# A change to a kernel

A Trainium2 kernel in Tile for eight cores. Each change is traced through the code before it is run; then its result is given, and at the end why.

## The inputs

From the reference program:

~~~python
D_MODEL = 1024
BATCH = 1
SEQ = 512
DEPTH = 1
N_POOL_GROUPS = 4
POOL_GROUP_DIM = 128
POOL_WIDTH = N_POOL_GROUPS * POOL_GROUP_DIM
POOL_WINDOWS = (2, 4, 8, 16)
ATT_HEADS = 4
ATT_QK_DIM = 64
ATT_V_DIM = 2 * ATT_QK_DIM
ATT_QK_WIDTH = ATT_HEADS * 2 * ATT_QK_DIM
ATT_WIDTH = ATT_HEADS * ATT_V_DIM
Q_BLOCK = 128
REC_HEADS = 4
REC_K_DIM = 128
REC_V_DIM = 128
REC_K_WIDTH = REC_HEADS * REC_K_DIM
REC_WIDTH = REC_HEADS * REC_V_DIM
REC_CHUNK = 64
N_BRANCHES = 3
FFN_HIDDEN = ((math.ceil(8 * D_MODEL / 3) + 255) // 256) * 256
NORM_EPS = 1e-6
IN_SIZES = (
    POOL_WIDTH,
    ATT_QK_WIDTH, ATT_QK_WIDTH, ATT_WIDTH,
    REC_K_WIDTH, REC_K_WIDTH, REC_K_WIDTH,
    REC_WIDTH, REC_WIDTH,
    N_BRANCHES * D_MODEL,
)
IN_COLS = (POOL_WIDTH + 2 * ATT_QK_WIDTH + ATT_WIDTH + 3 * REC_K_WIDTH
           + 2 * REC_WIDTH + N_BRANCHES * D_MODEL)
kernel_name = "hybrid_pool_diffattn_hgrn2_encoder"
_drawn_inputs = setup_float32
def setup_float32(seed: int = 0) -> dict:
    key = jax.random.key(0)
    ks = jax.random.split(key, 21)
    f32 = jnp.float32
    nrm = lambda k, shape: jax.random.normal(k, shape, f32)
    return {
        "x": nrm(ks[0], (BATCH, SEQ, D_MODEL)),
        "norm1_g": 1.0 + 0.02 * nrm(ks[1], (DEPTH, D_MODEL)),
        "w_in": nrm(ks[2], (DEPTH, D_MODEL, IN_COLS)) * D_MODEL ** -0.5,
        "pool_w": nrm(ks[3], (DEPTH, N_POOL_GROUPS, POOL_GROUP_DIM, POOL_GROUP_DIM)) * POOL_GROUP_DIM ** -0.5,
        "pool_scale": 1.0 + 0.1 * nrm(ks[4], (DEPTH, POOL_WIDTH)),
        "lam_q1": 0.1 * nrm(ks[5], (DEPTH, ATT_QK_DIM)),
        "lam_k1": 0.1 * nrm(ks[6], (DEPTH, ATT_QK_DIM)),
        "lam_q2": 0.1 * nrm(ks[7], (DEPTH, ATT_QK_DIM)),
        "lam_k2": 0.1 * nrm(ks[8], (DEPTH, ATT_QK_DIM)),
        "diff_norm_g": 1.0 + 0.02 * nrm(ks[9], (DEPTH, ATT_V_DIM)),
        "hgrn_lb": 0.5 * nrm(ks[10], (2, DEPTH, REC_K_WIDTH)),
        "hgrn_norm_g": 1.0 + 0.02 * nrm(ks[11], (DEPTH, REC_V_DIM)),
        "w_up_pool": nrm(ks[12], (DEPTH, POOL_WIDTH, D_MODEL)) * POOL_WIDTH ** -0.5,
        "w_up_attn": nrm(ks[13], (DEPTH, ATT_WIDTH, D_MODEL)) * ATT_WIDTH ** -0.5,
        "w_up_rec": nrm(ks[14], (DEPTH, REC_WIDTH, D_MODEL)) * REC_WIDTH ** -0.5,
        "w_out": nrm(ks[15], (DEPTH, D_MODEL, D_MODEL)) * D_MODEL ** -0.5,
        "norm2_g": 1.0 + 0.02 * nrm(ks[16], (DEPTH, D_MODEL)),
        "w_ffn_in": nrm(ks[17], (DEPTH, D_MODEL, 2 * FFN_HIDDEN)) * D_MODEL ** -0.5,
        "w_ffn_out": nrm(ks[18], (DEPTH, FFN_HIDDEN, D_MODEL)) * FFN_HIDDEN ** -0.5,
        "final_norm_g": 1.0 + 0.02 * nrm(ks[19], (D_MODEL,)),
    }
def setup_float32(seed=0):
    import zlib
    import numpy as np
    out = dict(_drawn_inputs(seed))
    spreads = {}
    factors = {'lam_q1': 64.0,
     'lam_k2': 3.634,
     'diff_norm_g': 6.507,
     'hgrn_norm_g': 22.987,
     'norm2_g': 4.542,
     'final_norm_g': 8.061,
     'pool_scale': 3.42}
    for name, (base, spread) in spreads.items():
        noise = np.random.default_rng([zlib.crc32(name.encode()), seed]).standard_normal(out[name].shape)
        drawn = base * np.exp(spread * noise) if base else spread * noise
        out[name] = __import__('jax').numpy.asarray(drawn.astype(out[name].dtype))
    for name, factor in factors.items():
        out[name] = (out[name] * factor).astype(out[name].dtype)
    return out
def setup_inputs():
    return {k: jnp.asarray(v).astype(jnp.bfloat16) for k, v in setup_float32(0).items()}
~~~

## The kernel

This version passes the check below. Parts that the changes do not touch are left out, as marked.

~~~python
import ml_dtypes
import numpy as np
from concourse import mybir
import concourse.bass as bass
A = mybir.AluOpType
AF = mybir.ActivationFunctionType
AX = mybir.AxisListType
BF = mybir.dt.bfloat16
F32 = mybir.dt.float32
U16 = mybir.dt.uint16
ds = bass.ds
NOSYNC = mybir.DependencyInfo(mybir.DependencyClass.NoSync, mybir.DependencyReason.DATA)
EPS = 1e-6
LEVELS = (1, 2, 4, 8, 16)
def input_shard_spec():
    return {}
def _bf(a):
    return np.ascontiguousarray(np.asarray(a, dtype=np.float32).astype(ml_dtypes.bfloat16))
def _tables():
    eye = np.eye(128, dtype=np.float32)
    q = np.arange(128)[:, None]
    toep = np.abs(q - (np.arange(896)[None, :] - 384)) - 256.0
# ... lines 23 to 29 left out
        hi = np.clip(t + w // 2 - 1, 0, 511)
# ... lines 31 to 50 left out
def kernel(tc, ins, outs):
    nc = tc.nc
    V, S, G, T, Y = nc.vector, nc.scalar, nc.gpsimd, nc.tensor, nc.sync
    out = outs[0][0]
    GROUPS = [list(range(8))]
# ... lines 56 to 60 left out
    NSH = shared_np.shape[1]
# ... lines 62 to 64 left out
    pid = Y.partition_id()
# ... lines 66 to 68 left out
    with tc.sbuf_pool(name="sb", bufs=1) as sb, tc.psum_pool(name="ps", bufs=1) as pp:
        def ST(name, shape, d=BF, **k):
            return sb.tile(shape, d, name=name, **k)
        def PT(tag, bufs, shape=(128, 512), d=F32):
            return pp.tile(list(shape), d, name=tag, tag=tag, bufs=bufs)
        act_prev, act_cur, act_set = [], [], []
        def act(*a, **k):
            i = S.activation(*a, **k)
            for p in act_set:
                tc.add_manual_dep(i.ins, p.ins.name, NOSYNC, reason="table phase")
            act_cur.append(i)
            return i
        def table(name):
            p = S.preload_act_table_set(name)
            for i in act_cur or act_set:
                tc.add_manual_dep(p.ins, i.ins.name, NOSYNC, reason="table phase")
            act_cur.clear()
            act_set[:] = [p]
        tp = lambda shape=(128, 512), d=F32: PT("tp", 2, shape, d)
# ... lines 88 to 95 left out
        S.dma_start(out=shr[:, 0:384], in_=shared_d[:, 0:384])
        S.dma_start(out=vec[0:8, :], in_=ins["norm1_g"][0].rearrange("(k p) -> k p", p=128))
        ident, flip, ones, mdiag = (shr[:, 128 * n:128 * n + 128] for n in range(4))
# ... lines 99 to 107 left out
        Y.dma_start(out=w_f[:], in_=w_in[:, :, ds(2560 + sd * 512 + hd * 128, 128)])
        Y.dma_start(out=w_q[:], in_=w_in[:, :, ds(2048 + hd * 128, 128)])
        Y.dma_start(out=shr[:, 384:NSH], in_=shared_d[:, 384:NSH])
        masks = ST("masks", [128, len(LEVELS), 128], U16)
        Y.dma_start(out=masks[:].rearrange("p l c -> p (l c)"), in_=masks_d[:, :])
        Y.dma_start(out=w_qk[:, :, 0:64], in_=w_in[:, :, ds(512 + pid * 64, 64)])
        Y.dma_start(out=w_qk[:, :, 64:128], in_=w_in[:, :, ds(1024 + pid * 64, 64)])
        Y.dma_start(out=vec[8:16, :], in_=ins["norm2_g"][0].rearrange("(k p) -> k p", p=128))
        Y.dma_start(out=vec[17:18, :], in_=ins["diff_norm_g"][0:1, :])
        Y.dma_start(out=vec[18:19, :], in_=ins["hgrn_norm_g"][0:1, :])
        Y.dma_start(out=vec[16:17, :], in_=ins["pool_scale"][0:1, ds(hd * 128, 128)])
        Y.dma_start(out=w_viu[:, :, 0:128], in_=w_in[:, :, ds(1536 + hd * 128, 128)])
        Y.dma_start(out=w_viu[:, :, 128:256], in_=w_in[:, :, ds(3584 + hd * 128, 128)])
        Y.dma_start(out=w_viu[:, :, 256:320], in_=w_in[:, :, ds(pid * 64, 64)])
        Y.dma_start(out=pcr[:], in_=percore_d[ds(pid, 1), :, :].rearrange("a p c -> (a p) c"))
        lamv = ST("lamv", [128, 4, 64])
        def lam(n):
            k = ("lam_q1", "lam_k1", "lam_q2", "lam_k2")[n]
            Y.dma_start(out=lamv[:, n, :], in_=ins[k][0:1, :].broadcast_to([128, 64]))
        lam(0)
        Y.dma_start(out=w_g[:], in_=w_in[:, :, ds(4096 + hd * 128, 128)])
        lam(1)
        pw = ST("pw", [128, 128])
# ... lines 131 to 133 left out
        w_up = ST("w_up", [128, 3, 4, 1024])
        Y.dma_start(out=pw[64:128, :], in_=ins["pool_w"][0].rearrange("g c d -> (g c) d")[ds(pid * 64, 64), :])
        Y.dma_start(out=w_gt[:, :, 0:256], in_=w_in[:, :, ds(4608 + pid * 256, 256)])
        lam(2)
        jdr = Y.snap((pid // 4) * 512 + sd * 256 + (hd % 2) * 128)
        Y.dma_start(out=w_gt[:, :, 256:384], in_=w_in[:, :, ds(6656 + jdr, 128)])
        lam(3)
        Y.dma_start(out=x_own[0:32, :], in_=x[ds(pid * 32, 32), :])
        small = {
            1: lambda: Y.dma_start(out=x_own[32:64, :], in_=x[ds(480 - pid * 32, 32), :]),
            0: lambda: Y.dma_start(out=mod16[:], in_=mod16_d[:, :]),
            2: lambda: Y.dma_start(out=gfin[:], in_=ins["final_norm_g"].rearrange("(b i) -> b i", i=256).unsqueeze(0).broadcast_to([32, 4, 256])),
        }
        def load_up(n, k):
            Y.dma_start(out=w_up[:, n], in_=ins[k][0].rearrange("(h p) c -> p h c", p=128))
            small[n]()
# ... lines 150 to 152 left out
        w_fi = ST("w_fi", [128, 8, 704])
        w_fo = ST("w_fo", [128, 3, 1024])
        wo_r = ins["w_out"][0].rearrange("(k p) c -> p k c", p=128)
        wfo_d = ins["w_ffn_out"][0]
        def load_out(qs, rcv=None, c=0):
            for q in qs:
                if rcv is not None:
                    G.tensor_copy(w_out[0:1, 2 * q, 0:1], rcv[0:1, 0, c:c + 1])
                Y.dma_start(out=w_out[:, 2 * q:2 * q + 2], in_=wo_r[:, 2 * q:2 * q + 2, :])
        load_out((0, 1))
        def load_fi(n, rcv, u):
            G.tensor_copy(w_fi[0:1, 4 * n, 352 * u:352 * u + 1], rcv[0:1, 0, 0:1])
            Y.dma_start(out=w_fi[:, 4 * n:4 * n + 4, 352 * u:352 * u + 352],
                        in_=w_ffi[:, 4 * n:4 * n + 4, ds(2816 * u + pid * 352, 352)])
        def load_fo(rcv):
            G.tensor_copy(w_fo[32:33, 0::2, 0:1], rcv[32:33, 0:2, 0:1])
            Y.dma_start(out=w_fo[:, 0:2, :], in_=wfo_d[ds(pid * 352, 256), :].rearrange("(k p) c -> p k c", p=128))
            Y.dma_start(out=w_fo[32:128, 2, :], in_=wfo_d[ds(pid * 352 + 256, 96), :])
        mhalf = ST("mhalf", [128, 1], F32)
        G.memset(mhalf[:], -0.5)
        phalf = ST("phalf", [128, 1], F32)
        G.memset(phalf[:], 0.5)
        epsc = ST("epsc", [128, 1], F32)
        G.memset(epsc[:], EPS)
        att = ST("att", [128, 4, 128])
        V.memset(att[:], 0.0)
        snd_g = [ST(f"snd_g{i}", [128, 8, 128 - 64 * i]) for i in range(2)]
        rcv_g = [ST(f"rcv_g{i}", [128, 8, 128 - 64 * i]) for i in range(2)]
        snd_a = ST("snd_a", [128, 8, 64])
        rcv_a = ST("rcv_a", [128, 8, 64])
        snd_b = ST("snd_b", [128, 8, 96])
        rcv_b = ST("rcv_b", [128, 8, 96])
        snd_c = ST("snd_c", [128, 8, 64])
        rcv_c = ST("rcv_c", [128, 8, 64])
        h2s = [ST(f"h2s{i}", [128, w]) for i, w in enumerate((128, 128, 256))]
        h2r = [ST(f"h2r{i}", [128, 8, w]) for i, w in enumerate((128, 128, 256))]
        fr = [ST(f"fr{i}", [128, 1024]) for i in range(4)]
        os_ = [ST(f"os{i}", [128, 256]) for i in range(2)]
        or_ = [ST(f"or{i}", [128, 8, 256]) for i in range(2)]
        shared_outs = [t[:] for t in (*rcv_g, rcv_a, rcv_b, rcv_c, *h2r, *fr, *or_)]
        with tc.collective(replica_groups=GROUPS, shared_outs=shared_outs, sems=24) as cc:
            sems = list(cc.sems)
            def send(dst, src, **k):
                dst, src = (t if isinstance(t, bass.AP) else t[:] for t in (dst, src))
                sem = sems.pop(0)
                inc = cc.remote_dma_broadcast_einops(dst, src, remote_sem=sem, **k)
                cc.wait_inc(sem, inc, acquire=[dst])
            wz = ST("wz", [128, 512])
# ... lines 201 to 206 left out
            V.memset(x_own[64:128, :], 0.0)
            G.memset(w_fo[0:32, 2, :], 0.0)
            pwm = mm()
            def warm(n, after=None, ps=None):
                for _ in range(n):
                    i = T.matmul((ps or pwm)[:], wz[:, 0:128], wz[:], start=True, stop=True)
                    if after is not None:
                        tc.add_manual_dep(i.ins, after.ins.name, NOSYNC, reason="PE order")
                return i
            table("exp_and_others")
            hT = ST("hT", [128, 8, 512])
            hT2 = ST("hT2", [128, 8, 512])
# ... lines 219 to 228 left out
            def squares(i):
                c = 512 if i < 2 else 640
                act(junk[:, 0:c], xt[i][:, 0:c], AF.Square, scale=1.0 / 32, accum_out=sa[i][:])
                V.tensor_tensor_reduce(junkf[:, 0:1024 - c], xt[i][:, c:1024], xt[i][:, c:1024], 1.0 / 1024, EPS,
                                       A.mult, A.add, ss[i][:])
            def stat(i):
                V.tensor_tensor(ss[i][:], ss[i][:], sa[i][:], op=A.add)
                G.tensor_tensor(rs[i][:], ss[i][:], mhalf[:], op=A.pow)
                if i < 2:
                    G.tensor_tensor(dgs[i][:], perm[:], rs[i][:].broadcast_to([128, 128]), op=A.mult)
            KG = (((0, 1, 2, 3), (4,), (5, 6, 7)), ((0, 1, 2, 3), (4,), (5, 6, 7)))
            def trans(i):
                pr_, ii = i // 2, i % 2
                for n, ks in enumerate(KG[pr_]):
                    if ii == 0:
                        mk = (tp, tp, rc) if pr_ == 0 else (rc, mm, lambda s_, d: PT("pz", 1, s_, d))
                        pts[pr_, n] = mk[n]((128, len(ks), 256), BF)
                    for k in ks:
                        T.transpose(pts[pr_, n][:, k - ks[0], 128 * ii:128 * ii + 128],
                                    xt[i][:, k * 128:k * 128 + 128], perm[:])
            def evac(pr_, kg, e):
                o = hT[:, kg, 256 * pr_:256 * pr_ + 256]
                n = [kg in ks for ks in KG[pr_]].index(True)
                p = pts[pr_, n][:, kg - KG[pr_][n][0]]
                if e is V:
                    V.tensor_scalar(o, p, g1[:, kg:kg + 1], None, op0=A.mult)
                else:
                    S.mul(o, p, g1[:, kg:kg + 1])
            def spread(i):
                if i == 0:
                    pts["bc"] = tp()
                return T.matmul(pts["bc"][:, 128 * i:128 * i + 128], ones, dgs[i][:], start=True, stop=True)
            def proj(ps, w, cols, pos=slice(0, 512), src=hT2, ks=(0, 5, 1, 6, 2, 7, 3, 4), after=None):
                for k in ks:
                    i = T.matmul(ps, w[:, k, cols], src[:, k, pos], start=(k == ks[0]), stop=(k == ks[-1]))
                    if after is not None:
                        follow(i, after)
            ET = mybir.EngineType
            with tc.manual_schedule(engines={ET.PE, ET.Activation, ET.DVE}):
# ... lines 268 to 277 left out
                trans(1)
                warm(3)
                for k in range(2):
                    evac(0, k, V)
# ... lines 282 to 290 left out
                stat(2)
                warm(1)
                evac(1, 0, V)
                stat(3)
# ... lines 295 to 303 left out
                fk = (0, 5, 1, 6, 2, 3, 7, 4)
                proj(pf[:, 0:256], w_f, slice(0, 128), slice(0, 256), src=hT, ks=fk)
                S.copy(rsb[:, 0:256], pts["bc"][:, 0:256])
                proj(pf[:, 256:512], w_f, slice(0, 128), slice(256, 512), src=hT, ks=fk)
                spread(2)
                lsp = spread(3)
                S.copy(rsb[:, 256:512], pts["bc"][:, 256:512])
                def hk(e, ks, *cs):
                    for c in cs:
                        for k in ks:
                            e.tensor_tensor(hT2[:, k, c], hT[:, k, c], rsb[:, c], op=A.mult)
                ha, hb, hall = slice(0, 256), slice(256, 512), slice(0, 512)
                pfs = ST("pfs", [128, 512], F32, tag="junkf")
                hk(G, (7, 3), ha, hb)
                hk(G, (4,), hall)
                hk(V, (0, 5, 1, 6), ha)
                V.tensor_tensor(pfs[:], pf[:], rsb[:], op=A.mult)
                hk(V, (0, 5, 1, 6), hb)
            def follow(a, b):
                tc.add_manual_dep(a.ins, b.ins.name, NOSYNC, reason="PE order")
            def slots(dst, lo, width):
                d = dst[:, :, lo:lo + width]
                return (d[:, :, 0:32], slice(0, 256)), (d[:, ::-1, 32:64], slice(256, 512))
            a2a = "R p S f -> S p R f"
            th = ST("th", [128, 512], F32, tag="th")
            f = ST("f", [128, 512], F32)
            K = ST("K", [128, 512])
            Q = ST("Q", [128, 512])
            qraw = ST("qraw", [128, 512])
            comp = ST("comp", [128, 128])
            a2 = ST("a2", [128, 2, 128])
            a4 = ST("a4", [128, 2, 256])
            viu = ST("viu", [128, 4, 320])
            pT = ST("pT", [128, 4, 512])
            vps, sps, pes, rts, kup, rcs = {}, {}, {}, {}, {}, {}
            def gate_mm(n, ps, ks=(0, 5, 1, 6, 2, 7, 3, 4)):
                for k in ks:
                    T.matmul(ps[:], w_gt[:, k, 128 * n:128 * n + 128], hT2[:, k, :], start=(k == 0), stop=(k == 4))
            def compact(kt, qt):
                ps = rc((128, 128))
                for b in range(16):
                    j, q = b // 4, b % 4
                    T.matmul(ps[32 * q:32 * q + 32, 32 * j:32 * j + 32], kt[:, 32 * b:32 * b + 32],
                             qt[:, 32 * b:32 * b + 32], start=True, stop=True, tile_position=(0, 32 * q))
                return ps
            def viu_mm(i, ks):
                if i not in vps:
                    vps[i] = PT("pz", 1, (128, 320))
                for k in ks:
                    T.matmul(vps[i][:], hT2[:, k, 128 * i:128 * i + 128], w_viu[:, k, :], start=(k == 0), stop=(k == 7))
                if 7 in ks:
                    S.copy(viu[:, i, :], vps[i][:])
            def score(i):
                sps[i] = mm()
                T.matmul(sps[i][:], qT[:, 128 * i:128 * i + 128], kT[:], start=True, stop=True)
            def softmax(i):
                ps = sps[i]
                nmx = ST(f"nmx{i}", [128, 1], F32)
                V.tensor_tensor_reduce(ps[:], ps[:], toep[:, 384 - 128 * i:896 - 128 * i], -1.0, 3.0e38,
                                       A.add, A.min, nmx[:])
                pes[i] = ST(f"pe{i}", [128, 512])
                rts[i] = ST(f"l{i}", [128, 1], F32)
                act(pes[i][:], ps[:], AF.Exp, bias=nmx[:], scale=-1.0, accum_out=rts[i][:])
            def recip(i):
                rcs[i] = ST(f"r{i}", [128, 1], F32)
                V.reciprocal(rcs[i][:], rts[i][:])
            def normal(i):
                V.tensor_scalar(pes[i][:], pes[i][:], rcs[i][:], None, op0=A.mult)
            def ptrans(i, e):
                pt = tp((128, 4, 128), BF)
                for k in range(4):
                    T.transpose(pt[:, k], pes[i][:, 128 * k:128 * k + 128], ident)
                e(pT[:, :, 128 * i:128 * i + 128], pt[:])
            def level(m):
# ... lines 378 to 423 left out
            def copies(m):
                for q in range(4):
                    i = G.tensor_copy(att[32 * q:32 * q + 32, :, 32 * q:32 * q + 32],
                                      comp[32 * q:32 * q + 32, :].rearrange("p (j t) -> p j t", t=32))
                    follow(i, kup[64])
            def total(m):
                tv = tots[m][:].rearrange("p (n h) -> p n h", h=2)
                tots[2 * m] = ST(f"tot{m}", [128, 256 // m], F32)
                V.tensor_tensor(tots[2 * m][:], tv[:, :, 0], tv[:, :, 1], op=A.mult)
            with tc.manual_schedule(engines={ET.PE, ET.Activation, ET.DVE, ET.Pool}):
# ... lines 434 to 505 left out
                ptrans(3, V.tensor_copy)
                lp = ST("lp", [128, 2, 64], F32)
                V.tensor_tensor(lp[:], lamv[:, 0::2], lamv[:, 1::2], op=A.mult)
                ls = ST("ls", [128, 2], F32)
                V.tensor_reduce(ls[:], lp[:], axis=AX.X, op=A.add)
            def gate_out(n, ps):
                for d, p in slots(snd_g[n // 2], 64 * (n % 2), 64):
                    act(d, ps[:, p].rearrange("e (s i) -> e s i", i=32), AF.Tanh, scale=0.5)
                if n > 0:
                    send(rcv_g[n - 1], snd_g[n - 1], rearrange=a2a)
                if n == 1:
                    load_out((2,), snd_g[0], 64)
                if n == 2:
                    load_out((3,), snd_g[1])
                    load_fi(0, snd_g[1], 0)
                    load_fi(0, rcv_g[1], 1)
                    load_fi(1, rcv_g[1], 0)
                    load_fi(1, rcv_g[1], 1)
            def stat_sq(n, o):
                sq = ST(f"sq{n}", [128, 256])
                act(sq[:], o[:].rearrange("p h t -> p (h t)"), AF.Square)
                return sq
            def stat_mm(sqs):
                ps = tp((128, 4))
                for n, sq in enumerate(sqs):
                    for c in range(2):
                        m = 2 * n + c
                        T.matmul(ps[:, m:m + 1], sq[:, 128 * c:128 * c + 128], ones[:, 0:1], start=True, stop=True)
                ms = ST("ms", [128, 4], F32)
                V.tensor_scalar(ms[:], ps[:], 1.0 / 128, EPS, op0=A.mult, op1=A.add)
                rv = ST("rv", [128, 4], F32)
                G.tensor_tensor(rv[:], ms[:], mhalf[:].broadcast_to([128, 4]), op=A.pow)
                return rv
            def stat_bc(n, rv):
                dg = ST(f"dg{n}", [128, 2, 128])
                pb = tp((128, 2, 128))
                for c in range(2):
                    m = 2 * n + c
                    if n == 0:
                        V.tensor_scalar(dg[:, c], ident, rv[:, m:m + 1], None, op0=A.mult)
                    else:
                        S.mul(dg[:, c], ident, rv[:, m:m + 1])
                    T.matmul(pb[:, c], ones, dg[:, c], start=True, stop=True)
                return pb[:].rearrange("p c q -> p (c q)").rearrange("p (h t) -> p h t", t=64)
            mts = {}
            JD = ((0, 1, 4, 5), (2, 3, 6, 7))
            def up_mm(n, y, e, alloc):
                ps = alloc((128, 4, 64))
                for q, jd in enumerate(JD[e]):
                    for h in range(4):
                        T.matmul(ps[:, q], w_up[:, n, h, 128 * jd:128 * jd + 128],
                                 y[:, h, ::-1] if e else y[:, h, :],
                                 start=(h == 0), stop=(h == 3))
                return ps
            def gate_mul(n, ps, e):
                mts[n, e] = ST(f"mt{n}{e}", [128, 4, 64])
                if n == 2:
                    V.scalar_tensor_tensor(mts[n, e][:], rcv_g[1][:, e::2], 1.0, ps[:], op0=A.add, op1=A.mult)
                    return
                src = rcv_g[0][:, 4 * n + e:4 * n + 4:2]
                V.scalar_tensor_tensor(mts[n, e][:].rearrange("p (a t) i -> p a (t i)", t=2), src, 1.0,
                                       ps[:].rearrange("p (a t) i -> p a (t i)", t=2), op0=A.add, op1=A.mult)
            with tc.manual_schedule(engines={ET.PE, ET.Activation, ET.DVE, ET.Pool}):
                pr = mm()
                for j in range(4):
# ... lines 571 to 630 left out
                hna = stat_bc(0, rv)
                px = [PT("pz", 1, (128, 4, 64)), rc((128, 4, 64))]
                for jo in range(8):
                    T.matmul(px[jo // 4][:, jo % 4], x_own[:, 128 * jo:128 * jo + 128], ident[:, 0:64],
                             start=(jo % 4 == 0), stop=False, skip_group_check=True)
                ya = ST("ya", [128, 4, 64])
                V.scalar_tensor_tensor(ya[:], oa[:], gatt[:], hna, op0=A.mult, op1=A.mult)
# ... lines 638 to 640 left out
                yp = ST("yp", [128, 4, 64])
                V.tensor_tensor(yp[:], rcv_b[:, 0::2, 0:64], rcv_b[:, 1::2, 63::-1], op=A.add)
                gg = ST("gg", [128, 4, 64])
                V.tensor_scalar(gg[:, :, 0:32], rcv_b[:, 0::2, 64:96], grec[:], None, op0=A.mult)
# ... lines 645 to 648 left out
                gate_out(2, pg2)
                table("natural_log_exp_and_others")
                pua = [up_mm(1, ya, e, mm) for e in range(2)]
                for e in range(2):
# ... lines 653 to 656 left out
                gate_mul(0, pup[1], 1)
                V.tensor_tensor(mts[0, 0][:], mts[0, 0][:], mts[1, 0][:], op=A.add)
                pur = [up_mm(2, yr, e, (mm, rc)[e]) for e in range(2)]
                gate_mul(2, pur[0], 0)
                V.tensor_tensor(mts[0, 1][:], mts[0, 1][:], mts[1, 1][:], op=A.add)
                V.tensor_tensor(mg[:, 0], mts[0, 0][:], mts[2, 0][:], op=A.add)
                gate_mul(2, pur[1], 1)
                V.tensor_tensor(mg[:, 1], mts[0, 1][:], mts[2, 1][:], op=A.add)
                for hf in range(2):
                    for e in range(2):
                        for j in range(4):
                            for jo in range(4 * hf, 4 * hf + 4):
                                lw = T.matmul(px[hf][:, jo % 4], w_out[:, JD[e][j], 128 * jo:128 * jo + 128],
                                              mg[:, e, j, ::-1] if e else mg[:, e, j, :], start=False, stop=(e == 1 and j == 3 and jo % 4 == 3),
                                              skip_group_check=True)
            sq2 = ST("sq2", [128, 8, 64])
            x1g = ST("x1g", [128, 8, 64], F32, tag="th")
            x1b = ST("x1b", [128, 8, 64])
            p2 = tp((128, 64))
            pw2 = rc()
            for hf in range(2):
                act(sq2[:, 4 * hf:4 * hf + 4], px[hf][:], AF.Square)
            for hf in range(2):
                V.tensor_tensor(x1g[:, 4 * hf:4 * hf + 4], px[hf][:],
                                vv[:, 8 + 4 * hf:12 + 4 * hf].unsqueeze(2).broadcast_to([128, 4, 64]), op=A.mult)
            warm(2, lw, pw2)
            for jo in range(8):
                l2 = T.matmul(p2[:], ones, sq2[:, jo, :], start=(jo == 0), stop=(jo == 7))
            warm(5, l2, pw2)
            ln2 = ST("ln2", [128, 64], F32)
            act(ln2[:], p2[:], AF.Ln, scale=1.0 / 1024, bias=epsc[:])
            rs2 = ST("rs2", [128, 64], F32)
            rs2_i = act(rs2[:], ln2[:], AF.Exp, scale=-0.5)
            prev = None
            for n, t in enumerate((slice(0, 16), slice(16, 32), slice(32, 64))):
                w = t.stop - t.start
                hi = V.tensor_tensor(h2s[n][:].rearrange("p (k i) -> p k i", i=w), x1g[:, :, t],
                                     rs2[:, t].unsqueeze(1).broadcast_to([128, 8, w]), op=A.mult)
                if prev is not None:
                    follow(hi, prev)
                prev = hi
                send(h2r[n], h2s[n], repeat="R p f -> S p R f")
                if n == 0:
                    for hf in range(2):
                        xi = V.tensor_copy(x1b[:, 4 * hf:4 * hf + 4], px[hf][:])
                        follow(xi, prev)
                        prev = xi
            load_fo(h2r[1][:, 0:2, 0:1])
            table("silu_and_others")
            px1 = tp((64, 8, 128), BF)
            for jo in range(8):
                lx = T.transpose(px1[:, jo], x1b[:, jo, :], ident)
            warm(3, lx, pw2)
            x1t = ST("x1t", [64, 1024])
            S.copy(x1t[:], px1[:].rearrange("p k i -> p (k i)"))
            x1d = nc.dram_tensor("x1d", [64, 1024], BF, kind="Internal")
            Y.dma_start(out=x1d[:, :], in_=x1t[:])
            x1z = ST("x1z", [128, 2, 256])
            for o in range(2):
                Y.dma_start(out=x1z[64 * o:64 * o + 64], in_=x1d[:, :].rearrange(
                    "(q o a) (b i) -> o (a b) q i", o=2, a=16, i=256)[o])
            pzt = [lambda: PT("pz", 1, (128, 256)), lambda: tp((128, 256))]
            fs = [ST(f"fs{i}", [128, 1024], tag=f"xt{i}") for i in range(4)]
            hids = [ST(f"hid{hf}", [128, 3, 2, 8, 16]) for hf in range(2)]
            for hid in hids:
                G.memset(hid[0:32, 2].rearrange("p j r a -> p (j r a)"), 0.0)
            fps = {}
            def ffn_in(hf, n, part=None, mid=None):
                hid, rw = hids[hf], 128
                if part != 1:
                    fps[hf, n] = mm((128, 2, 256))
                ps = fps[hf, n]
                def mms(u, h2, lo, w):
                    h2v = h2[:].rearrange("p r (k i) -> p r k i", i=w)
                    o = ps[0:rw, u, lo:lo + 8 * w].rearrange("p (r i) -> p r i", i=w)
                    c0 = 352 * u + 128 * n
                    for k in range(8):
                        T.matmul(o, w_fi[:, k, c0:c0 + rw], h2v[:, :, k, :], start=(k == 0), stop=(k == 7))
                        if k == 6 and mid is not None and u == 1:
                            mid()
                for u in range(2):
                    if hf == 0 and part != 1:
                        mms(u, h2r[0], 0, 16)
                    if hf == 0 and part != 0:
                        mms(u, h2r[1], 128, 16)
                    if hf == 1 and part in (None, u):
                        mms(u, h2r[2], 0, 32)
                if part == 0:
                    return
                sg = ST(f"sg{hf}{n}", [128, 256])
                act(sg[0:rw], ps[0:rw, 0], AF.Silu)
                if hf == 0:
                    V.tensor_tensor(hid[0:rw, n].rearrange("p j r a -> p (j r a)"), sg[0:rw], ps[0:rw, 1], op=A.mult)
                else:
                    V.tensor_tensor(hid[0:rw, n].rearrange("p j r a -> p r j a"),
                                    sg[0:rw].rearrange("p (r j a) -> p r j a", r=8, j=2),
                                    ps[0:rw, 1].rearrange("p (r j a) -> p r j a", r=8, j=2), op=A.mult)
            w_fb = ST("w_fb", [128, 8, 64], tag="w_q")
            w_fa = ST("w_fa", [128, 8, 128], tag="w_f")
            def ffn_tail(hf, mid=None, post=None):
                hid = hids[hf]
                def tok(k, jj):
                    if hf == 0:
                        return h2r[jj][:].rearrange("p r (k i) -> p r k i", i=16)[:, :, k, :]
                    return h2r[2][:].rearrange("p r (k i) -> p r k i", i=32)[:, :, k, 16 * jj:16 * jj + 16]
                pb = rc((128, 128))
                for k in range(8):
                    for jj in range(2):
                        q = 64 * jj
                        T.matmul(pb[q:q + 64].rearrange("p (r i) -> p r i", i=16), w_fb[:, k, :],
                                 tok(k, jj), start=(k == 0), stop=(k == 7), tile_position=(0, q))
                sb_ = ST(f"sb{hf}", [128, 128])
                for jj in range(2):
                    act(sb_[64 * jj + 32:64 * jj + 64], pb[64 * jj:64 * jj + 32], AF.Silu)
                pa = mm((128, 2, 128))
                for k in range(8):
                    if hf == 0:
                        for jj in range(2):
                            T.matmul(pa[:, jj].rearrange("p (r i) -> p r i", i=16), w_fa[:, k, :], tok(k, jj),
                                     start=(k == 0 and jj == 0), stop=(k == 7), skip_group_check=True)
                    else:
                        T.matmul(pa[:].rearrange("p a b -> p (a b)").rearrange("p (r i) -> p r i", i=32),
                                 w_fa[:, k, :], h2r[2][:].rearrange("p r (k i) -> p r k i", i=32)[:, :, k, :],
                                 start=(k == 0), stop=(k == 7))
                    if k == 0:
                        if mid is not None:
                            mid()
                        for jj in range(2):
                            q = slice(64 * jj + 32, 64 * jj + 64)
                            V.tensor_tensor(hid[32:64, 2, jj].rearrange("p r a -> p (r a)"), sb_[q], pb[q], op=A.mult)
                if post is not None:
                    post()
                sg = ST(f"sg{hf}2", [128, 256])
                act(sg[64:128], pa[0:64].rearrange("p j t -> p (j t)"), AF.Silu)
                if hf == 0:
                    V.tensor_tensor(hid[64:128, 2].rearrange("p j r a -> p (j r a)"), sg[64:128],
                                    pa[64:128].rearrange("p j t -> p (j t)"), op=A.mult)
                else:
                    V.tensor_tensor(hid[64:128, 2].rearrange("p j r a -> p r j a"),
                                    sg[64:128].rearrange("p (r j a) -> p r j a", r=8, j=2),
                                    pa[64:128].rearrange("p j t -> p (j t)").rearrange("p (r j a) -> p r j a", r=8, j=2),
                                    op=A.mult)
            fs_i = []
            CUT = ((0, 512, 1024), (0, 512, 1024), (0, 256, 512, 768, 1024), (0, 256, 512, 768, 896, 1024))
            ON_ACT = ((0,), (0,), (1, 3), (0, 4))
            PUT = ({1: 0}, {1: 0}, {1: 0, 3: 512}, {1: 0, 2: 512, 4: 768})
            def ffn_out(p):
                hid, jj, cut = hids[p // 2], p % 2, CUT[p]
                pss = {}
                def part(c, ns):
                    w = cut[c + 1] - cut[c]
                    if c not in pss:
                        tag = (rc, tp) if p < 2 else (rc, mm) if p == 2 else (mm, rc)
                        pss[c] = tag[c % 2]((128, w))
                    for n in ns:
                        T.matmul(pss[c][:], hid[:, n, jj].rearrange("p r a -> p (r a)"),
                                 w_fo[:, n, cut[c]:cut[c + 1]], start=(n == 0), stop=(n == 2))
                def done(c):
                    fs_i.append((S.copy if c in ON_ACT[p] else V.tensor_copy)(fs[p][:, cut[c]:cut[c + 1]], pss[c][:]))
                    if c in PUT[p]:
                        lo, hi = PUT[p][c], cut[c + 1]
                        send(fr[p][:, lo:hi], fs[p][:, lo:hi], rearrange="R (S a) f -> S (R a) f")
                cs = range(len(cut) - 1)
                if p < 3:
                    for c in cs:
                        part(c, (0, 1))
                    for c in cs:
                        part(c, (2,))
                        done(c)
                else:
                    for c in cs:
                        part(c, (0, 1, 2))
                        done(c)
            pzs = {}
            def fin_res(p):
                pz = pzt[p % 2]()
                T.matmul(pz[:], ident, x1z[:, p // 2, :], start=True, stop=False)
                return pz
            def fin_sum(p, mid=None):
                hf, jj = p // 2, p % 2
                o = 64 * jj
                pz = pzs.pop(p, None) or fin_res(p)
                for b in range(4):
                    T.matmul(pz[:], zsel[:, 67 - o - b:195 - o - b], fr[p][:, 256 * b:256 * b + 256],
                             start=False, stop=(b == 3))
                    if b == 1 and mid is not None:
                        mid()
                sj = ST(f"sj{p}", [128, 256])
# ... lines 845 to 850 left out
            def fin_g(p, pz):
                r = slice(64 * (p % 2), 64 * (p % 2) + 64)
                V.tensor_tensor(zg[r], pz[r], gfin[r], op=A.mult)
            def fin_rs(p, pz, sz):
                pm = rc((128, 1))
                T.matmul(pm[:], mod16[:], sz[:], start=True, stop=True)
                mz = ST(f"mz{p}", [128, 1], F32)
                rz = ST(f"rz{p}", [128, 1], F32)
                if p < 2:
                    V.tensor_scalar(mz[:], pm[:], 1.0 / 1024, EPS, op0=A.mult, op1=A.add)
                    G.tensor_tensor(rz[:], mz[:], mhalf[:], op=A.pow)
                else:
                    act(mz[:], pm[:], AF.Ln, scale=1.0 / 1024, bias=epsc[:])
                    act(rz[:], mz[:], AF.Exp, scale=-0.5)
                return pz, rz
            os_i = []
            zg = ST("zg", [128, 256], F32)
            TOK = ((0, 16), (0, 16), (0, 16), (0, 12, 16))
            def rows_of(p, n):
                return slice(64 * (p % 2) + 4 * TOK[p][n], 64 * (p % 2) + 4 * TOK[p][n + 1])
# ... lines 871 to 913 left out
            for p in range(4):
                jj = p % 2
                o5 = out.rearrange("(hf r jj a) (b i) -> hf jj a b r i", hf=2, r=8, jj=2, b=4)[p // 2, jj]
                for n in range(len(TOK[p]) - 1):
# ... lines 918 to 922 left out
                    if p in (1, 2):
                        tc.add_manual_dep(od.ins, (os_i[3] if p == 2 else fs_i[-4]).ins.name, mybir.DependencyInfo(
                            mybir.DependencyClass.Sync, mybir.DependencyReason.DATA), reason="last gather first")
~~~

## The check

Each version is built for the chip and then run in the instruction-level simulator with its race detector on. The run must end, and the outputs must be finite and agree with the reference within bounds. A version can fail by a data race, a semaphore race, a deadlock, NaN or inf, wrong values, a read of memory that it has not written, or a refusal by the build. The simulator fills memory that was never written with NaN and refuses most reads of bytes that still belong to an earlier tile. Tile gives a tile its slot at its first write; tiles of one tag take their slots in the order in which the code first writes them, while other ready work may be reordered; a deadlock over slots is found when the kernel is built.

## Change 1, to the kernel above

~~~diff
--- before.py
+++ after.py
@@ -166,8 +166,9 @@
                         in_=w_ffi[:, 4 * n:4 * n + 4, ds(2816 * u + pid * 352, 352)])
         def load_fo(rcv):
             G.tensor_copy(w_fo[32:33, 0::2, 0:1], rcv[32:33, 0:2, 0:1])
-            Y.dma_start(out=w_fo[:, 0:2, :], in_=wfo_d[ds(pid * 352, 256), :].rearrange("(k p) c -> p k c", p=128))
-            Y.dma_start(out=w_fo[32:128, 2, :], in_=wfo_d[ds(pid * 352 + 256, 96), :])
+            a = Y.dma_start(out=w_fo[:, 0:2, :], in_=wfo_d[ds(pid * 352, 256), :].rearrange("(k p) c -> p k c", p=128))
+            b = Y.dma_start(out=w_fo[32:128, 2, :], in_=wfo_d[ds(pid * 352 + 256, 96), :])
+            return a, b
         mhalf = ST("mhalf", [128, 1], F32)
         G.memset(mhalf[:], -0.5)
         phalf = ST("phalf", [128, 1], F32)
@@ -184,8 +185,8 @@
         rcv_b = ST("rcv_b", [128, 8, 96])
         snd_c = ST("snd_c", [128, 8, 64])
         rcv_c = ST("rcv_c", [128, 8, 64])
-        h2s = [ST(f"h2s{i}", [128, w]) for i, w in enumerate((128, 128, 256))]
-        h2r = [ST(f"h2r{i}", [128, 8, w]) for i, w in enumerate((128, 128, 256))]
+        h2s = [ST(f"h2s{i}", [128, w]) for i, w in enumerate((128, 160, 256))]
+        h2r = [ST(f"h2r{i}", [128, 8, w]) for i, w in enumerate((128, 160, 256))]
         fr = [ST(f"fr{i}", [128, 1024]) for i in range(4)]
         os_ = [ST(f"os{i}", [128, 256]) for i in range(2)]
         or_ = [ST(f"or{i}", [128, 8, 256]) for i in range(2)]
@@ -326,9 +327,9 @@
                 return (d[:, :, 0:32], slice(0, 256)), (d[:, ::-1, 32:64], slice(256, 512))
             a2a = "R p S f -> S p R f"
             th = ST("th", [128, 512], F32, tag="th")
-            f = ST("f", [128, 512], F32)
-            K = ST("K", [128, 512])
-            Q = ST("Q", [128, 512])
+            f = ST("f", [128, 512], F32, tag="f")
+            K = ST("K", [128, 512], tag="K")
+            Q = ST("Q", [128, 512], tag="Q")
             qraw = ST("qraw", [128, 512])
             comp = ST("comp", [128, 128])
             a2 = ST("a2", [128, 2, 128])
@@ -515,9 +516,9 @@
                     send(rcv_g[n - 1], snd_g[n - 1], rearrange=a2a)
                 if n == 1:
                     load_out((2,), snd_g[0], 64)
+                    load_fi(0, snd_g[0], 0)
                 if n == 2:
                     load_out((3,), snd_g[1])
-                    load_fi(0, snd_g[1], 0)
                     load_fi(0, rcv_g[1], 1)
                     load_fi(1, rcv_g[1], 0)
                     load_fi(1, rcv_g[1], 1)
@@ -674,43 +675,53 @@
             x1b = ST("x1b", [128, 8, 64])
             p2 = tp((128, 64))
             pw2 = rc()
-            for hf in range(2):
-                act(sq2[:, 4 * hf:4 * hf + 4], px[hf][:], AF.Square)
-            for hf in range(2):
-                V.tensor_tensor(x1g[:, 4 * hf:4 * hf + 4], px[hf][:],
-                                vv[:, 8 + 4 * hf:12 + 4 * hf].unsqueeze(2).broadcast_to([128, 4, 64]), op=A.mult)
-            warm(2, lw, pw2)
-            for jo in range(8):
-                l2 = T.matmul(p2[:], ones, sq2[:, jo, :], start=(jo == 0), stop=(jo == 7))
-            warm(5, l2, pw2)
             ln2 = ST("ln2", [128, 64], F32)
-            act(ln2[:], p2[:], AF.Ln, scale=1.0 / 1024, bias=epsc[:])
             rs2 = ST("rs2", [128, 64], F32)
-            rs2_i = act(rs2[:], ln2[:], AF.Exp, scale=-0.5)
-            prev = None
-            for n, t in enumerate((slice(0, 16), slice(16, 32), slice(32, 64))):
+            px1 = tp((64, 8, 128), BF)
+            def gvec(hf, w):
+                return vv[:, 8 + 4 * hf:12 + 4 * hf].unsqueeze(2).broadcast_to([128, 4, w])
+            def raw(hf):
+                V.tensor_tensor(h2s[0][:, 64 * hf:64 * hf + 64].rearrange("p (k i) -> p k i", i=16),
+                                px[hf][:, :, 0:16], gvec(hf, 16), op=A.mult)
+            def x1_t(hf):
+                for jo in range(4 * hf, 4 * hf + 4):
+                    T.transpose(px1[:, jo], x1b[:, jo, :], ident)
+            def scaled(n, t):
                 w = t.stop - t.start
-                hi = V.tensor_tensor(h2s[n][:].rearrange("p (k i) -> p k i", i=w), x1g[:, :, t],
-                                     rs2[:, t].unsqueeze(1).broadcast_to([128, 8, w]), op=A.mult)
-                if prev is not None:
-                    follow(hi, prev)
-                prev = hi
+                V.tensor_tensor(h2s[n][:, 0:8 * w].rearrange("p (k i) -> p k i", i=w), x1g[:, :, t],
+                                rs2[:, t].unsqueeze(1).broadcast_to([128, 8, w]), op=A.mult)
                 send(h2r[n], h2s[n], repeat="R p f -> S p R f")
-                if n == 0:
-                    for hf in range(2):
-                        xi = V.tensor_copy(x1b[:, 4 * hf:4 * hf + 4], px[hf][:])
-                        follow(xi, prev)
-                        prev = xi
-            load_fo(h2r[1][:, 0:2, 0:1])
-            table("silu_and_others")
-            px1 = tp((64, 8, 128), BF)
-            for jo in range(8):
-                lx = T.transpose(px1[:, jo], x1b[:, jo, :], ident)
-            warm(3, lx, pw2)
+            h4 = lambda t, hf: t[:, 4 * hf:4 * hf + 4]
+            with tc.manual_schedule(engines={ET.PE, ET.Activation, ET.DVE}):
+                raw(0)
+                act(h4(sq2, 0), px[0][:], AF.Square)
+                V.tensor_copy(h4(x1b, 0), px[0][:])
+                raw(1)
+                send(h2r[0], h2s[0], repeat="R p f -> S p R f")
+                act(h4(sq2, 1), px[1][:], AF.Square)
+                V.tensor_tensor(h4(x1g, 0)[:, :, 16:64], px[0][:, :, 16:64], gvec(0, 48), op=A.mult)
+                V.tensor_copy(h4(x1b, 1), px[1][:])
+                V.tensor_tensor(h4(x1g, 1)[:, :, 16:64], px[1][:, :, 16:64], gvec(1, 48), op=A.mult)
+                x1_t(0)
+                warm(2, None, pw2)
+                for jo in range(8):
+                    T.matmul(p2[:], ones, sq2[:, jo, :], start=(jo == 0), stop=(jo == 7))
+                x1_t(1)
+                warm(2, None, pw2)
+                act(ln2[:], p2[:], AF.Ln, scale=1.0 / 1024, bias=epsc[:])
+                act(rs2[:], ln2[:], AF.Exp, scale=-0.5)
+                table("silu_and_others")
+                V.tensor_copy(h2s[1][:, 128:144], rs2[:, 0:16])
+                V.tensor_tensor(h2s[1][:, 144:160], rs2[:, 0:16], h2s[1][:, 128:144], op=A.subtract)
+                scaled(1, slice(16, 32))
+                scaled(2, slice(32, 64))
+            rst = ST("rst", [128, 2, 128], F32, tag="Q")
+            rsq = rst[:, 0].rearrange("p (r i) -> p r i", i=16)
+            fo_i = load_fo(h2r[1][:, 0:2, 0:1])
             x1t = ST("x1t", [64, 1024])
             S.copy(x1t[:], px1[:].rearrange("p k i -> p (k i)"))
             x1d = nc.dram_tensor("x1d", [64, 1024], BF, kind="Internal")
-            Y.dma_start(out=x1d[:, :], in_=x1t[:])
+            follow(Y.dma_start(out=x1d[:, :], in_=x1t[:]), fo_i[1])
             x1z = ST("x1z", [128, 2, 256])
             for o in range(2):
                 Y.dma_start(out=x1z[64 * o:64 * o + 64], in_=x1d[:, :].rearrange(
@@ -721,13 +732,18 @@
             for hid in hids:
                 G.memset(hid[0:32, 2].rearrange("p j r a -> p (j r a)"), 0.0)
             fps = {}
+            gu = ST("gu", [128, 4, 128], F32, tag="f")
+            gt = ST("gt", [128, 2, 128], F32, tag="K")
+            def rescale(o, p):
+                V.tensor_tensor(o.rearrange("p (r i) -> p r i", i=16), p.rearrange("p (r i) -> p r i", i=16),
+                                rsq[0:p.shape[0]], op=A.mult)
             def ffn_in(hf, n, part=None, mid=None):
                 hid, rw = hids[hf], 128
                 if part != 1:
                     fps[hf, n] = mm((128, 2, 256))
                 ps = fps[hf, n]
                 def mms(u, h2, lo, w):
-                    h2v = h2[:].rearrange("p r (k i) -> p r k i", i=w)
+                    h2v = h2[:, :, 0:8 * w].rearrange("p r (k i) -> p r k i", i=w)
                     o = ps[0:rw, u, lo:lo + 8 * w].rearrange("p (r i) -> p r i", i=w)
                     c0 = 352 * u + 128 * n
                     for k in range(8):
@@ -743,11 +759,19 @@
                         mms(u, h2r[2], 0, 32)
                 if part == 0:
                     return
-                sg = ST(f"sg{hf}{n}", [128, 256])
-                act(sg[0:rw], ps[0:rw, 0], AF.Silu)
+                sg = ST(f"sg{hf}{n}", [128, 256], tag=f"sg{n}")
                 if hf == 0:
-                    V.tensor_tensor(hid[0:rw, n].rearrange("p j r a -> p (j r a)"), sg[0:rw], ps[0:rw, 1], op=A.mult)
+                    if n == 0:
+                        V.tensor_tensor(rsq, h2r[1][:, :, 128:144], h2r[1][:, :, 144:160], op=A.add)
+                    rescale(gu[:, 2 * n], ps[:, 0, 0:128])
+                    rescale(gu[:, 2 * n + 1], ps[:, 1, 0:128])
+                    act(sg[:, 0:128], gu[:, 2 * n], AF.Silu)
+                    act(sg[:, 128:256], ps[:, 0, 128:256], AF.Silu)
+                    V.tensor_tensor(hid[:, n, 0].rearrange("p r a -> p (r a)"), sg[:, 0:128], gu[:, 2 * n + 1], op=A.mult)
+                    V.tensor_tensor(hid[:, n, 1].rearrange("p r a -> p (r a)"), sg[:, 128:256], ps[:, 1, 128:256],
+                                    op=A.mult)
                 else:
+                    act(sg[0:rw], ps[0:rw, 0], AF.Silu)
                     V.tensor_tensor(hid[0:rw, n].rearrange("p j r a -> p r j a"),
                                     sg[0:rw].rearrange("p (r j a) -> p r j a", r=8, j=2),
                                     ps[0:rw, 1].rearrange("p (r j a) -> p r j a", r=8, j=2), op=A.mult)
@@ -757,7 +781,7 @@
                 hid = hids[hf]
                 def tok(k, jj):
                     if hf == 0:
-                        return h2r[jj][:].rearrange("p r (k i) -> p r k i", i=16)[:, :, k, :]
+                        return h2r[jj][:, :, 0:128].rearrange("p r (k i) -> p r k i", i=16)[:, :, k, :]
                     return h2r[2][:].rearrange("p r (k i) -> p r k i", i=32)[:, :, k, 16 * jj:16 * jj + 16]
                 pb = rc((128, 128))
                 for k in range(8):
@@ -766,8 +790,11 @@
                         T.matmul(pb[q:q + 64].rearrange("p (r i) -> p r i", i=16), w_fb[:, k, :],
                                  tok(k, jj), start=(k == 0), stop=(k == 7), tile_position=(0, q))
                 sb_ = ST(f"sb{hf}", [128, 128])
+                if hf == 0:
+                    rescale(gt[0:64, 0], pb[0:64])
+                bs = [gt[:, 0] if hf == 0 else pb, pb]
                 for jj in range(2):
-                    act(sb_[64 * jj + 32:64 * jj + 64], pb[64 * jj:64 * jj + 32], AF.Silu)
+                    act(sb_[64 * jj + 32:64 * jj + 64], bs[jj][64 * jj:64 * jj + 32], AF.Silu)
                 pa = mm((128, 2, 128))
                 for k in range(8):
                     if hf == 0:
@@ -783,15 +810,18 @@
                             mid()
                         for jj in range(2):
                             q = slice(64 * jj + 32, 64 * jj + 64)
-                            V.tensor_tensor(hid[32:64, 2, jj].rearrange("p r a -> p (r a)"), sb_[q], pb[q], op=A.mult)
+                            V.tensor_tensor(hid[32:64, 2, jj].rearrange("p r a -> p (r a)"), sb_[q], bs[jj][q], op=A.mult)
                 if post is not None:
                     post()
-                sg = ST(f"sg{hf}2", [128, 256])
-                act(sg[64:128], pa[0:64].rearrange("p j t -> p (j t)"), AF.Silu)
+                sg = ST(f"sg{hf}2", [128, 256], tag="sg2")
                 if hf == 0:
-                    V.tensor_tensor(hid[64:128, 2].rearrange("p j r a -> p (j r a)"), sg[64:128],
-                                    pa[64:128].rearrange("p j t -> p (j t)"), op=A.mult)
+                    rescale(gt[:, 1], pa[:, 0])
+                    for jj, p in enumerate((gt[:, 1], pa[:, 1])):
+                        act(sg[64:128, 128 * jj:128 * jj + 128], p[0:64], AF.Silu)
+                        V.tensor_tensor(hid[64:128, 2, jj].rearrange("p r a -> p (r a)"),
+                                        sg[64:128, 128 * jj:128 * jj + 128], p[64:128], op=A.mult)
                 else:
+                    act(sg[64:128], pa[0:64].rearrange("p j t -> p (j t)"), AF.Silu)
                     V.tensor_tensor(hid[64:128, 2].rearrange("p j r a -> p r j a"),
                                     sg[64:128].rearrange("p (r j a) -> p r j a", r=8, j=2),
                                     pa[64:128].rearrange("p j t -> p (j t)").rearrange("p (r j a) -> p r j a", r=8, j=2),
~~~

### Trace

1. The hunks in order.
 - `load_fo` returns its two DMA instructions.
 - `h2s[1]` and `h2r[1]` grow from 128 to 160 columns.
 - `f`, `K` and `Q` get explicit tags.
 - `load_fi(0, …, 0)` moves from `gate_out(2)` to `gate_out(1)`, with `snd_g[0]` as marker source.
 - The second norm is rewritten under `manual_schedule` for PE, Activation and DVE. `h2s[0]` is sent unscaled, and `rs2[:, 0:16]` rides in `h2s[1]` columns 128 to 159.
 - `rst` takes tag `Q`; the `x1d` store is placed behind `fo_i[1]`.
 - `gu` and `gt` take tags `f` and `K`; `rescale` is added.
 - `ffn_in` and `ffn_tail` rescale token group 0 for `hf == 0`; the `sg` tiles share tags across `hf`.

2. Sizes of shared slots. `f` is 512 F32, 2048 bytes, and `gu` is 4×128 F32, 2048 bytes. `K` is 512 BF, 1024 bytes, and `gt` is 256 F32, 1024 bytes. `Q` and `rst` are also 1024 bytes each. New growth is 64 bytes in `h2s[1]` and 512 in `h2r[1]`, while three 512-byte `sg` slots go away, so space falls.

3. Could the early `load_fi` read an unwritten marker? It reads `snd_g[0][0:1, 0, 0:1]`. `slots(snd_g[0], 0, 64)` in `gate_out(0)` writes `d[:, :, 0:32]`, which covers slot 0, column 0. The copy into `w_fi[0:1, 0, 0:1]` precedes the DMA that overwrites the same bytes, and Tile tracks that overlap. The DMA fills k 0 to 3, columns 0 to 351. The other three quarters still come from `gate_out(2)`, so all four are loaded once.

4. Is `h2s[0]` fully written before its send? `raw(0)` writes columns 0 to 63 and `raw(1)` 64 to 127, as k 0 to 3 and 4 to 7 with 16 tokens each. The send follows both. `vv[:, 8:12]` and `vv[:, 12:16]` are the same gains that the old x1g code used. Each instruction has one PSUM input, `px[hf]`.

5. Is `h2s[1]` fully written? Columns 128 to 143 take the bf16 of `rs2[:, 0:16]`, 144 to 159 the remainder, and `scaled(1, …)` writes 0 to 127. The send stands after all three. `scaled(2, …)` has w = 32 and writes all 256 columns of `h2s[2]`. The send count stays at three, in the order 0, 1, 2, so the `sems` list is consumed as before.

6. `x1g` is now written only at tokens 16 to 63. Does anything read 0 to 15? The printed reads are `x1g[:, :, 16:32]` and `x1g[:, :, 32:64]`. Closed.

7. PSUM slots. `p2` and `px1` are both `tp`, which has two buffers. The first write is now to `px1` by `x1_t(0)`, then `p2`. Slots go at first write, so the tile() order does not matter. Earlier `tp` tiles in the printed code, such as those of `stat_bc`, have readers before this block. `p2` is freed by Ln, and `px1` by the later `S.copy(x1t…)`. `px1` is 8×128 BF, 2048 bytes, exactly a bank. `pw2` is one `rc` tile as before; `px[1]` and `pur[1]` already coexist in `rc`.

8. Can the manual order deadlock? Activation runs Square 0, Square 1, Ln, Exp, table. DVE runs raw 0, copy 0, raw 1, x1g 0, copy 1, x1g 1, then the rs2 users. PE runs x1_t(0), warm, eight p2 matmuls, x1_t(1), warm. The p2 matmuls need both Squares, Ln needs p2, and DVE needs Exp last. Every dependency points backward in program order. x1_t(1) needs copy 1, which needs nothing from PE beyond the finished `px`.

9. ACT and DVE both read `px[0]`. The Trainium skill's page on PSUM says even two reads of one bank × quadrant collide. The dependency that prevents this is Tile's: it serializes two engines on one bank within a tensor. `manual_schedule` fixes order and does not remove those waits.

10. Does the partition layout of `rs2` suit the rescale? `p2 = ones.T @ sq2` gives the same sum on all 128 partitions, so each partition holds each token's factor. At the receiver, `rsq[p, r, i]` is sender r's token i, high plus low part. PSUM column r·16 + i in `ps[:, u, 0:128]` has the same order, from `o = … (r i)`. Scaling after a linear matmul equals scaling before it. One bf16 value plus its bf16 remainder keeps the factor precise enough.

11. In `ffn_in(0, n)`, group 1 uses `ps[:, u, 128:256]` unscaled, correctly, since `h2r[1]` tokens were scaled. `mms` slices `h2[:, :, 0:8*w]`: 128 of 160 for group 1, 256 of 256 for `h2r[2]`. `hid[:, n, 0]` and `[:, n, 1]` match the former j order. Inputs `sg` and `gu` both start at partition 0.

12. `ffn_tail(0)`: `gt[0:64, 0]` is `pb[0:64]` times `rsq[0:64]`. For jj = 0, `sb_[32:64]` comes from `gt[0:32, 0]`, and the product reads `sb_[32:64]` and `gt[32:64, 0]`, both in quadrant 1. The Trainium skill's VectorE page warns about two SBUF inputs in different quadrants; here they agree. For jj = 1, `pb[64:96]` and `pb[96:128]` serve as before. In the second half, `gt[:, 1]` covers 128 partitions, and `sg[64:128]` meets `gt[64:128, 1]`, both quadrant 2.

13. Is `rsq` written before its first read? It is written in `ffn_in(0, 0)` past the `part == 0` return. Calls sit in omitted lines 871 to 913; a tail or `ffn_in(0, 1)` completed earlier would read unwritten bytes. The printed lines do not show that order. Partition `n == 0` is the natural first.

14. Tag `sg0` at `hf` 1 waits for the last reads of its `hf` 0 tile. Those are DVE products that depend on nothing from `hf` 1, so no printed cycle exists.

15. `follow(x1d store, fo_i[1])` queues the store behind the `w_fo` loads, which wait for the marker copy from `h2r[1]`. All cores send `h2s[1]` without needing `x1d`, so no loop crosses the cores. `x1z` still depends on the store through DRAM tracking.

16. Removed names `rs2_i`, `lx`, `l2` and `prev` have no later use in the printed lines; a use in an omitted line cannot be ruled out. `table("silu_and_others")` still follows Exp and precedes every Silu, with `act_cur` ordering it.

17. Weighing: no printed fault stands. The riskiest new access is the read of `rsq` in `rescale`, covered by `if n == 0: V.tensor_tensor(rsq, …)` provided that call comes first. A pass is forecast, with residual risk in the omitted call order and names.

Verdict before the run: it passes the check (chance of passing: 80 in 100).

### Result

The version passed the check.

## Why change 1 passed

A near version produced NaN or inf:

~~~text
concourse.bass_interp.WorkerFailure: Worker process crashed during simulation: 2 (exit code 1)
Worker 2 raised bass_rust.NonfiniteError: h2s1_181 has 128 nan elements, 0.625%
~~~

From that version to this one:

~~~diff
--- before.py
+++ after.py
@@ -330,5 +330,5 @@
             f = ST("f", [128, 512], F32, tag="f")
             K = ST("K", [128, 512], tag="K")
-            Q = ST("Q", [128, 512])
+            Q = ST("Q", [128, 512], tag="Q")
             qraw = ST("qraw", [128, 512])
             comp = ST("comp", [128, 128])
@@ -712,8 +712,10 @@
                 act(rs2[:], ln2[:], AF.Exp, scale=-0.5)
                 table("silu_and_others")
-                V.tensor_copy(h2s[1][:, 128:160].bitcast(F32), rs2[:, 0:16])
+                V.tensor_copy(h2s[1][:, 128:144], rs2[:, 0:16])
+                V.tensor_tensor(h2s[1][:, 144:160], rs2[:, 0:16], h2s[1][:, 128:144], op=A.subtract)
                 scaled(1, slice(16, 32))
                 scaled(2, slice(32, 64))
-            rsq = h2r[1][:, :, 128:160].bitcast(F32)
+            rst = ST("rst", [128, 2, 128], F32, tag="Q")
+            rsq = rst[:, 0].rearrange("p (r i) -> p r i", i=16)
             fo_i = load_fo(h2r[1][:, 0:2, 0:1])
             x1t = ST("x1t", [64, 1024])
@@ -760,4 +762,6 @@
                 sg = ST(f"sg{hf}{n}", [128, 256], tag=f"sg{n}")
                 if hf == 0:
+                    if n == 0:
+                        V.tensor_tensor(rsq, h2r[1][:, :, 128:144], h2r[1][:, :, 144:160], op=A.add)
                     rescale(gu[:, 2 * n], ps[:, 0, 0:128])
                     rescale(gu[:, 2 * n + 1], ps[:, 1, 0:128])
~~~

The change ships the per-token factor to the peers inside `h2s[1]`, a bf16 tile, next to the scaled group-1 columns. The place where that could most easily break is the form in which the factor sits in those 32 extra columns.

The near version wrote it as `V.tensor_copy(h2s[1][:, 128:160].bitcast(F32), rs2[:, 0:16])`: 16 raw fp32 words per partition in a tile declared bf16. The low half of an fp32 word is arbitrary mantissa bits. Read as bf16, a half with all exponent bits set and a nonzero mantissa is a NaN, though the fp32 value is finite. The message names `h2s1_181`: 128 of 128 × 160 = 20480 elements is 0.625%. That fits one token's low half, identical on all 128 partitions because `ones` spreads the same sum everywhere. The finiteness check tests an operand in the dtype of the view through which it is read, and `send(h2r[n], h2s[n], repeat="R p f -> S p R f")` reads the tile with no bitcast, so as bf16.

The passing version writes real bf16 values: `V.tensor_copy(h2s[1][:, 128:144], rs2[:, 0:16])` and the remainder by `op=A.subtract`. The receiver adds both in fp32: `V.tensor_tensor(rsq, h2r[1][:, :, 128:144], h2r[1][:, :, 144:160], op=A.add)`. `rsq` now needs storage, so `rst` takes tag `Q`: 2 × 128 × 4 = 1024 bytes, as is `Q`'s 512 × 2.

On a chip. No chip run of this version is shown, and a pass in the simulator leaves that open.

The trace in hindsight. The forecast was right. Steps 5 and 10 decided it: every column of `h2s[1]` is written before its send, and value plus remainder restores the factor. Step 5 did not ask whether the bytes are finite as bf16, which is what the near version broke.

Step 7's "The first write is now to `px1` by `x1_t(0)`, then `p2`" holds: the code writes them in that order, and the block is under `manual_schedule` for PE. Step 15's "so no loop crosses the cores" agrees with the run.

Steps 13 and 16 rested on left-out lines: the order of the `ffn_in` and `ffn_tail` calls, and uses of `rs2_i`, `lx`, `l2` and `prev`. The result settles both, and the slot-cycle doubt of step 14.

To carry over. When a change packs fp32 data into a tile of a narrower dtype by `bitcast`, check whether each half is finite in the dtype of every view through which the bytes are read, since the simulator judges them so; a read or send without a bitcast takes the tile's declared dtype. Splitting into a bf16 value and its bf16 remainder avoids this.
